# A change to a kernel

A Trainium2 kernel in raw Bass for eight cores. Each change is traced through the code before it is run; then its result is given, and at the end why.

## The inputs

From the reference program:

~~~python
D_MODEL = 1024
BATCH = 8
SEQ = 2048
DEPTH = 2
DEC_BATCH = 128
DEC_SEQ = 1
PAST_LEN = 8192
PAGE_SIZE = 128
N_A_LAYERS = DEPTH // 2
N_B_LAYERS = DEPTH - N_A_LAYERS
N_DENSE = (DEPTH + 1) // 2
N_MOE = DEPTH // 2
CONV_WIDTH = 31
CONV_CTX = CONV_WIDTH - 1
HEAD_DIM = 64
N_HEADS = D_MODEL // HEAD_DIM
N_KV_HEADS = 4
GROUP = N_HEADS // N_KV_HEADS
WINDOW = 128
BLOCK = WINDOW
D_FF = 2816
N_EXPERTS = 8
TOP_K = 2
D_EXPERT = 3584
PLE_DIM = 256
EPS = 1e-6
kernel_name = 'yoco_conformer_swa_sink_moe_decode_step'
def setup_inputs(seed: int = 0) -> dict:
    key = jax.random.key(seed)
    ks = iter(jax.random.split(key, 64))
    f32 = jnp.float32
    def nrm(shape, scale):
        return jax.random.normal(next(ks), shape, f32) * scale
    def gain(shape):
        return 1.0 + nrm(shape, 0.02)
    qd = N_HEADS * HEAD_DIM
    kvd = N_KV_HEADS * HEAD_DIM
    return {
        'x_prompt': nrm((BATCH, SEQ, D_MODEL), 1.0),
        'x_sample': nrm((DEC_BATCH, DEC_SEQ, D_MODEL), 1.0),
        'state_conv': nrm((N_A_LAYERS, DEC_BATCH, CONV_CTX, D_MODEL), 0.5),
        'cache_k': nrm((DEC_BATCH, WINDOW, N_KV_HEADS, HEAD_DIM), 1.0),
        'cache_v': nrm((DEC_BATCH, WINDOW, N_KV_HEADS, HEAD_DIM), 1.0),
        'p_prompt': nrm((DEPTH, BATCH, SEQ, PLE_DIM), 1.0),
        'p_sample': nrm((DEPTH, DEC_BATCH, DEC_SEQ, PLE_DIM), 1.0),
        'norm_mix': gain((DEPTH, D_MODEL)),
        'norm_ffn': gain((DEPTH, D_MODEL)),
        'norm_ple': gain((DEPTH, D_MODEL)),
        'conv_w_pw1': nrm((N_A_LAYERS, D_MODEL, 2 * D_MODEL), D_MODEL ** -0.5),
        'conv_b_pw1': nrm((N_A_LAYERS, 2 * D_MODEL), 0.02),
        'conv_w_dw': nrm((N_A_LAYERS, CONV_WIDTH, D_MODEL), CONV_WIDTH ** -0.5),
        'conv_b_dw': nrm((N_A_LAYERS, D_MODEL), 0.02),
        'conv_ln_g': gain((N_A_LAYERS, D_MODEL)),
        'conv_ln_b': nrm((N_A_LAYERS, D_MODEL), 0.02),
        'conv_w_pw2': nrm((N_A_LAYERS, D_MODEL, D_MODEL), D_MODEL ** -0.5),
        'conv_b_pw2': nrm((N_A_LAYERS, D_MODEL), 0.02),
        'norm_kv': gain((D_MODEL,)),
        'w_k': nrm((D_MODEL, kvd), D_MODEL ** -0.5),
        'w_v': nrm((D_MODEL, kvd), D_MODEL ** -0.5),
        'k_norm': gain((HEAD_DIM,)),
        'w_q': nrm((N_B_LAYERS, D_MODEL, qd), D_MODEL ** -0.5),
        'q_norm': gain((N_B_LAYERS, HEAD_DIM)),
        'sinks': nrm((N_B_LAYERS, N_HEADS), 0.5),
        'w_o': nrm((N_B_LAYERS, qd, D_MODEL), qd ** -0.5),
        'ffn_w_gate': nrm((N_DENSE, D_MODEL, D_FF), D_MODEL ** -0.5),
        'ffn_w_up': nrm((N_DENSE, D_MODEL, D_FF), D_MODEL ** -0.5),
        'ffn_w_down': nrm((N_DENSE, D_FF, D_MODEL), D_FF ** -0.5),
        'moe_w_router': nrm((N_MOE, D_MODEL, N_EXPERTS), D_MODEL ** -0.5),
        'moe_b_router': nrm((N_MOE, N_EXPERTS), 0.01),
        'moe_w_gate': nrm((N_MOE, N_EXPERTS, D_MODEL, D_EXPERT), D_MODEL ** -0.5),
        'moe_w_up': nrm((N_MOE, N_EXPERTS, D_MODEL, D_EXPERT), D_MODEL ** -0.5),
        'moe_w_down': nrm((N_MOE, N_EXPERTS, D_EXPERT, D_MODEL), D_EXPERT ** -0.5),
        'ple_w_gate': nrm((DEPTH, D_MODEL, D_MODEL), D_MODEL ** -0.5),
        'ple_w_proj': nrm((DEPTH, PLE_DIM, D_MODEL), PLE_DIM ** -0.5),
    }
~~~

## The kernel

This version passes the check below. Parts that the changes do not touch are left out, as marked.

~~~python
import numpy as np
import concourse.bass as bass
import concourse.mybir as mybir
from concourse.bass_utils import run_bass_kernel_spmd
F32 = mybir.dt.float32
BF16 = mybir.dt.bfloat16
I32 = mybir.dt.int32
AF = mybir.ActivationFunctionType
ALU = mybir.AluOpType
AX = mybir.AxisListType
NCORES = 8
D = 1024
SEQ = 2048
NS = 16
NT = SEQ + NS
TT = [(0, 512), (512, 512), (1024, 512), (1536, 512), (2048, NS)]
CT = [(b * 128, 128) for b in range(16)] + [(SEQ, NS)]
DFF = 2816
NFB = DFF // 256
DEX = 3584
NEXP = 8
# ... lines 22 to 29 stand in the diff
    q = np.arange(128)[None, :]
    c[:, C_ID:C_ID + 128] = np.eye(128, dtype=np.float32)
    c[:, C_ONESM:C_ONESM + 128] = 1.0 / 1024.0
    c[:, C_ONES:C_ONES + 128] = 1.0
    c[:, C_MC:C_MC + 512] = np.tile((q >= k).astype(np.float32), (1, 4))
    c[:, C_MP:C_MP + 512] = np.tile((k >= q).astype(np.float32), (1, 4))
    for a in range(4):
# ... lines 37 to 42 stand in the diff
class Res:
    __slots__ = ("w", "rs", "excl")
    def __init__(self, excl=False):
        self.w = None
        self.rs = {}
        self.excl = excl
def rl_(n):
    return [Res() for _ in range(n)]
class Sched:
# ... lines 52 to 57 left out
        self.waited = {e: {} for e in self.E}
# ... lines 59 to 69 left out
        self.waited[e][key] = val
    def deps(self, e, r, w):
        need = {}
        for res in r:
            if res.w is not None:
                k, v = res.w
                if v > need.get(k, 0):
                    need[k] = v
        for res in w:
            if res.w is not None:
                k, v = res.w
                if v > need.get(k, 0):
                    need[k] = v
            for k, v in res.rs.items():
                if v > need.get(k, 0):
                    need[k] = v
        for k, v in need.items():
            if k == "pe" and e == "pe":
                continue
            self.wait(e, k, v)
# ... lines 90 to 97 left out
    def op(self, e, fn, r=(), w=(), after=()):
        xr = [x for x in r if x.excl]
        if xr:
            r = [x for x in r if not x.excl]
            w = list(w) + xr
        self.deps(e, r, list(w) + list(after))
        inst = fn(self.E[e])
        self.cnt[e] += 1
        inst.then_inc(self.semh[e], 1)
        self.mark((e, self.cnt[e]), r, w)
    def dma(self, q, out, in_, sem, r=(), w=(), after=()):
        self._sem(sem)
        self.deps(q, r, list(w) + list(after))
        inst = self.E[q].dma_start(out=out, in_=in_)
        self.cnt[sem] += 16
        inst.then_inc(self.semh[sem], 16)
        self.mark((sem, self.cnt[sem]), r, w)
    def dmam(self, q, out, in_, sem, res, r=(), after=()):
        self._sem(sem)
        self.deps(q, r, list(after))
        inst = self.E[q].dma_start(out=out, in_=in_)
        self.cnt[sem] += 16
        inst.then_inc(self.semh[sem], 16)
        self.mark((sem, self.cnt[sem]), r, [res])
    def idma(self, out, oo, in_, io, sem, r=(), w=(), after=()):
        self._sem(sem)
        self.deps("pool", r, list(w) + list(after))
        inst = self.nc.gpsimd.indirect_dma_start(out=out, out_offset=oo, in_=in_, in_offset=io)
        self.cnt[sem] += 16
        inst.then_inc(self.semh[sem], 16)
        self.mark((sem, self.cnt[sem]), r, w)
    def barrier(self, engines=("pe", "act", "dve", "pool", "sp")):
# ... lines 130 to 134 left out
    def finish(self):
        for k in list(self.semh.keys()):
            if k != "sp":
                self.wait("sp", k, self.cnt[k])
def build():
    nc = bass.Bass("TRN2", target_bir_lowering=False)
    S = Sched(nc)
    def din(name, shape):
        return nc.dram_tensor(name, list(shape), F32, kind="ExternalInput").ap()
    def dout(name, shape):
        return nc.dram_tensor(name, list(shape), F32, kind="ExternalOutput").ap()
    x = din("x", [SEQ, D]); xs = din("xs", [NS, D]); sc = din("sc", [NS, 30, D])
# ... lines 147 to 153 stand in the diff
    ffn_gu = din("ffn_gu", [NFB, 128, 4096]); ffn_dn = din("ffn_dn", [NFB, 128, 2048])
    w_r = din("w_r", [D, 8]); b_r = din("b_r", [1, 8])
    moe_gu = din("moe_gu", [NEXP, 14, 128, 4096]); moe_dn = din("moe_dn", [NEXP, 2, 128, 28 * 512])
    plg = din("plg", [2, 128, 8 * D]); plp = din("plp", [2, 128, 2 * D])
    consts = din("consts", [128, NCONST])
    y = dout("y", [SEQ, D]); ys = dout("ys", [NS, D]); convp = dout("convp", [30, D])
    kp = dout("kp", [128, 256]); vp = dout("vp", [128, 256])
    convs = dout("convs", [NS, 30, D]); ks = dout("ks", [NS, 128, 256]); vs = dout("vs", [NS, 128, 256])
# ... lines 162 to 167 stand in the diff
    ARENA = 212800
    arena = nc.alloc_sbuf_tensor("arena", [128, ARENA // 4], F32)
    def size_of(shape, dt):
        n = 2 if dt == BF16 else 4
        for s_ in shape[1:]:
            n *= s_
        return n
    def view(off, shape, dt=F32, p0=0):
        nb_ = size_of(shape, dt)
        assert off % 4 == 0 and nb_ % 4 == 0 and off + nb_ <= ARENA, (off, nb_)
        ap = arena[p0:p0 + shape[0], off // 4:(off + nb_) // 4]
        if dt != F32:
            ap = ap.bitcast(dt)
        if len(shape) == 3:
            ap = ap.rearrange("p (a b) -> p a b", a=shape[1])
        elif len(shape) == 4:
            ap = ap.rearrange("p (a b c) -> p a b c", a=shape[1], b=shape[2])
        return ap
# ... lines 186 to 194 left out
    banks = [nc.alloc_psum_tensor("pb%d" % i, [128, 512], F32) for i in range(8)]
    b_r_ = [Res(excl=True) for _ in range(8)]
    free = list(range(8))
    def tk():
        return free.pop(0)
    def rl(*bs):
        for b in bs:
            free.append(b)
# ... lines 203 to 221 left out
    def mmgroup(bk, ncols, pairs, r, prow=128):
        def fn(e):
            last = None
            for i, (l, rr) in enumerate(pairs):
                last = e.matmul(banks[bk][0:prow, 0:ncols], l, rr, start=(i == 0), stop=(i == len(pairs) - 1))
            return last
        S.op("pe", fn, r=list(r), w=[b_r_[bk]])
    def wl(dst, src, sem, res, after=()):
        S.dma("pool", dst.rearrange("p (a f) -> p a f", f=2048), src.rearrange("p (a f) -> p a f", f=2048), sem, w=[res], after=after)
    cn = Region(206208, ARENA)
    ident, identb = cn([128, 128]), cn([128, 128], BF16)
# ... lines 233 to 240 stand in the diff
    gk, gq, gkq = cn([128, 64]), cn([128, 64]), cn([128, 64])
    epsc = cn([128, 1])
    mhalf = cn([128, 20])
    const_r, par_r, esb_r, gk_r, mh_r = rl_(5)
    B1A, B1G, BDW, LNG, LNB = 0, 8, 16, 24, 32
    def pcol(i):
        return PT[:, i:i + 1]
    HS = [view(b * 4096, [128, D]) for b in range(17)]
    H_r = rl_(17)
    xnF = view(69632, [128, 8, NT], BF16)
    xnF_r = rl_(17)
# ... lines 252 to 257 left out
    def rms_stat(i, blk, nr, src, junk, r, w, after=()):
# ... lines 259 to 263 left out
    def rms_apply(i, blk, nr, dst, src, gain, r, w, after=()):
        S.op("dve", lambda e: e.scalar_tensor_tensor(out=dst, in0=src, scalar=rsd[i][0:nr, blk:blk + 1], in1=gain[0:nr, :], op0=ALU.mult, op1=ALU.mult),
             r=r + [rsd_r[i][blk]], w=w, after=after)
    def tr8(bk, src, nr, r):
# ... lines 268 to 272 left out
        S.op("pe", fx, r=r + [const_r], w=[b_r_[bk]])
    def tr8_out(bk, nr):
        return bfb(bk)[:, :].rearrange("p (c t) -> p c t", c=8)[:, :, 0:nr]
    def gload(dst, src, sem, res, after=()):
        S.dma("sp", dst, src.to_broadcast([128, D]), sem, w=[res], after=after)
    xnT = view(164224, [128, 8, NT], BF16)
    xnT_r = rl_(17)
    sT, sT_r = xnT, [[Res() for _ in TT] for _ in range(8)]
    cb = [view(t * 16384, [128, 8, 512]) for t in range(4)] + [view(65536, [128, 8, NS])]
    cb_r = [rl_(8) for _ in TT]
# ... lines 283 to 290 stand in the diff
    W2 = view(102656, [128, 8, D], BF16)
    b2hl = view(119040, [2, D], BF16)
    b2t = view(121088, [1, D], BF16)
    gF0 = view(123136, [128, D])
    selbc = view(127232, [128, 4, 128])
    cbb = [view(131328 + i * 1024, [128, 512], BF16) for i in range(2)]
    csq = [view(133376 + i * 1024, [128, 512], BF16) for i in range(2)]
    sq = view(67584, [128, 8, NS], BF16)
    xb0 = [view(135424 + i * 2048, [128, D], BF16) for i in range(2)] + [view(114944 + i * 2048, [128, D], BF16) for i in range(2)]
    selbc_r = Res()
# ... lines 301 to 327 stand in the diff
        S.dma("sp", xst[i][0:nr, :], x[c0:c0 + nr, :] if b < 16 else xs[:, :], "xst%d" % i, w=[xst_r[i]])
    S.dma("sp", ident, consts[:, C_ID:C_ID + 128], "c0", w=[const_r])
    gload(g0, norm_mix[0:1, :], "g0", g0_r)
    for b in range(6):
        load_x(b)
# ... lines 333 to 372 stand in the diff
        S.op("pool", lambda e: e.tensor_scalar(out=gkq, in0=gkq, scalar1=0.125, scalar2=None, op0=ALU.mult), w=[gk_r])
        S.op("pool", lambda e: e.tensor_scalar(out=gq, in0=gq, scalar1=0.125, scalar2=None, op0=ALU.mult), w=[gk_r])
    def norm0(b):
        c0, nr = CT[b]
        i, j = b % 6, b % 4
        rms_stat(0, b, nr, xst[i][0:nr, :], xb0[j][0:nr, :], [xst_r[i]], [xb0_r[j]])
        yield
        rms_apply(0, b, nr, xb0[j][0:nr, :], xst[i][0:nr, :], g0, [xst_r[i], g0_r], [xb0_r[j]])
# ... lines 381 to 383 left out
        bk, = yield from get(1)
# ... lines 385 to 399 left out
    def pw1(c, t):
        s0, n = TT[t]
        W = W1[c % 3]
        bA, bG = tk(), tk()
        xr = xnT_r[4 * t:4 * t + 4] if t < 4 else [xnT_r[16]]
        mmgroup(bG, n, [(W[:, 1, kc, :], xnT[:, kc, s0:s0 + n]) for kc in range(8)], r=[W1_r[c % 3]] + xr)
        mmgroup(bA, n, [(W[:, 0, kc, :], xnT[:, kc, s0:s0 + n]) for kc in range(8)], r=[W1_r[c % 3]] + xr)
        ti = ntmp()
# ... lines 408 to 423 stand in the diff
            bk = tk()
            S.op("pe", lambda e: e.transpose(out=banks[bk][0:nr, 0:128], in_=uu[:, 0:nr], identity=ident), r=[ur, const_r], w=[b_r_[bk]])
            S.op("act", lambda e: e.copy(out=cst[t - 3][0:nr, c * 128:(c + 1) * 128], in_=banks[bk][0:nr, 0:128]), r=[b_r_[bk]], w=[cst_r[t - 3]],
                 after=xst_r if c == 0 else [])
            rl(bk)
            if c == 7:
                if t == 3:
                    S.dma("sp", convp[:, :], cst[0][0:30, :], "cst", r=[cst_r[0]])
                else:
# ... lines 433 to 455 stand in the diff
        S.op("dve", lambda e: e.tensor_scalar(out=cbb[k], in0=banks[bC][:, 0:n], scalar1=pcol(BDW + c), scalar2=None, op0=ALU.add), r=[b_r_[bC], par_r], w=[cbb_r[k]])
        S.op("act", lambda e: e.activation(out=csq[k], in_=banks[bC][:, 0:n], func=AF.Square, bias=pcol(BDW + c)), r=[b_r_[bC], par_r], w=[csq_r[k]])
        rl(bC)
    def stats(c, t):
        k = (c * 4 + t) % 2
        ps = slice(32 * t, 32 * t + 32)
# ... lines 462 to 483 stand in the diff
            tick(norm0(nx))
            nx += 1
        if t == 4:
            while live:
                tick()
# ... lines 489 to 497 stand in the diff
    wl(W2.rearrange("p k f -> p (k f)"), w2p, "w2", W2_r, after=xst_r[3:6] + xb0_r[2:4])
    S.dma("pool", b2hl[0:1, :], b_pw2[:, :], "b2", w=[b2_r])
    gload(gF0, norm_ffn[0:1, :], "gF0", gF0_r)
    b2lo_r = Res()
    for h_ in range(2):
        hs = slice(h_ * 512, h_ * 512 + 512)
        S.dma("sp", b2f, b_pw2[:, hs], "b2f", w=[b2lo_r])
        S.op("pool", lambda e: e.tensor_tensor(out=b2t[:, hs], in0=b2f, in1=b2hl[0:1, hs], op=ALU.subtract), r=[b2_r], w=[b2lo_r])
# ... lines 506 to 511 stand in the diff
        S.op("dve", lambda e: e.reciprocal(out=lnR, in_=lnR), w=[tmp_r[0]])
        S.op("dve", lambda e: e.scalar_tensor_tensor(out=lnN, in0=banks[bkM][:, :], scalar=-1.0, in1=lnR, op0=ALU.mult, op1=ALU.mult),
             r=[b_r_[bkM], tmp_r[0]], w=[tmp_r[1]])
        rl(bkM, bkQ)
    def ln_small():
        n = NS
        C, C_r = cb[4], cb_r[4]
        bM, bQ = tk(), tk()
        S.op("act", lambda e: e.copy(out=sq, in_=C), r=C_r, w=[sq_r])
        mmgroup(bM, n, [(onesm, sq[:, c, :]) for c in range(8)], r=[sq_r, par_r])
        S.op("act", lambda e: e.activation(out=sq, in_=C, func=AF.Square), r=C_r, w=[sq_r])
# ... lines 523 to 532 left out
    def ln_out(t, cs):
        s0, n = TT[t]
# ... lines 535 to 537 left out
    def ln_x(t):
        for b in range(4 * t, min(4 * t + 4, 17)):
            c0, nr = CT[b]
            S.dma("sp", HS[b][0:nr, :], x[c0:c0 + nr, :] if b < 16 else xs[:, :], "hx%d" % b, w=[H_r[b]],
                  after=cb_r[t] + ([pcs_r, usf_r, u30_r, sq_r] if b == 16 else []))
    def LN(t):
# ... lines 544 to 547 left out
        for q4 in range(4):
            cs = slice(q4 * 2, q4 * 2 + 2)
            S.op("dve", lambda e: e.tensor_tensor(out=C[:, cs], in0=C[:, cs], in1=banks[bR][:, :].unsqueeze(1).to_broadcast([128, 2, 512]), op=ALU.mult),
                 r=[b_r_[bR]], w=C_r[cs])
            S.op("dve", lambda e: e.tensor_tensor(out=C[:, cs], in0=C[:, cs], in1=banks[bN][:, :].unsqueeze(1).to_broadcast([128, 2, 512]), op=ALU.add),
                 r=[b_r_[bN]], w=C_r[cs])
            if q4 == 3:
                rl(bR, bN)
            ln_out(t, range(q4 * 2, q4 * 2 + 2))
            yield
# ... lines 558 to 564 stand in the diff
        for half in range(2):
            hs = slice(half * 512, half * 512 + 512)
            bk, = yield from get(1)
            def fn(e):
                last = None
                for kc in range(8):
                    e.matmul(banks[bk][0:nr, :], sT[:, kc, c0:c0 + nr], W2[:, kc, hs], start=(kc == 0), stop=False)
                return e.matmul(banks[bk][0:nr, :], ones_b[0:2, 0:nr], b2hl[:, hs], start=False, stop=True)
            S.op("pe", fn, r=[sT_r[c][t] for c in range(8)] + [W2_r, b2_r, par_r], w=[b_r_[bk]])
            S.op("dve", lambda e: e.tensor_tensor(out=HS[b][0:nr, hs], in0=HS[b][0:nr, hs], in1=banks[bk][0:nr, :], op=ALU.add), r=[b_r_[bk]], w=[H_r[b]])
# ... lines 575 to 581 left out
        bk, = yield from get(1)
# ... lines 583 to 594 left out
    bkM, bkQ = tk(), tk()
    for c in range(8):
        if c + 1 < 8:
            diag(c + 1)
            if c + 3 < 8:
                load_w1(c + 3)
# ... lines 601 to 606 stand in the diff
            if c == 7 and t == 2:
# ... lines 608 to 618 stand in the diff
    def load_set(n):
        i = n % 3
# ... lines 621 to 626 stand in the diff
        tick()
    ln_out(4, range(8))
    ln_x(4)
    for t in range(4):
# ... lines 631 to 639 left out
    def fgu(n, fc, t):
        s0, w = TF[t]
        W, _ = sets[n % 3]
        bA, bB = tk(), tk()
# ... lines 644 to 646 left out
        ti = ntmp()
# ... lines 648 to 651 left out
    def fdn(n, b, half):
        c0, nr = CT[b]
        _, Wd_ = sets[n % 3]
        hs = slice(half * 512, half * 512 + 512)
        bk = tk()
# ... lines 657 to 664 left out
    Wg0_r, Wp0_r, gP0_r, xz_r, yz_r, gKV_r, gM1_r, hd0 = rl_(8)
# ... lines 666 to 671 left out
    for n in range(NFB):
# ... lines 673 to 682 left out
        if n == 1:
            S.op("pool", lambda e: e.memset(xz, 0.0), w=[xz_r], after=allsT)
            for e_ in range(NEXP):
                r0 = e_ * ROWS
# ... lines 687 to 705 left out
    sg = [T3([128, 512]) for _ in range(2)]
# ... lines 707 to 723 left out
    G_OF = {b: i for i, l_ in enumerate(GRP) for b in l_}
# ... lines 725 to 747 left out
    slot = [sm([128, 17], I32) for _ in range(2)]
# ... lines 749 to 754 left out
    HD_r = rl_(17)
    scat_r = []
# ... lines 757 to 760 left out
    for en in ("act", "dve", "pool", "sp"):
# ... lines 762 to 765 left out
    def load_p(li, b, dst, res, sem):
        c0, nr = CT[b]
        S.dma("sp", dst[0:nr, :], pp[li, c0:c0 + nr, :] if b < 16 else psm[li, :, :], sem, w=[res])
    def A1(b):
        c0, nr = CT[b]
# ... lines 771 to 776 left out
        bk, = yield from get(1)
        def fp(e):
# ... lines 779 to 786 left out
        bk, = yield from get(1)
# ... lines 788 to 791 left out
        for half in range(2):
            hs = slice(half * 512, half * 512 + 512)
            bA, bB = yield from get(2)
# ... lines 795 to 802 left out
    def A2(b):
        c0, nr = CT[b]
# ... lines 805 to 811 left out
        bk, = yield from get(1)
# ... lines 813 to 816 left out
        bk, = yield from get(1)
# ... lines 818 to 857 left out
        for pr in range(2):
# ... lines 859 to 875 left out
        bk, = yield from get(1)
# ... lines 877 to 891 left out
    def B1(b):
        i3 = POS[b] % 3
        kbs = [b - 1, b] if b > 0 else [b]
        def scores(g):
            pr, gg = g // 2, g % 2
# ... lines 897 to 931 left out
        bk, = yield from get(1)
# ... lines 933 to 948 left out
    def SK():
        S.dma("pool", Kst, ck[:, :, :].rearrange("s k d -> k s d"), "kst", w=[Kst_r], after=H_r[0:6] + xnt_r[1:7] + HD_r[0:6])
        S.dma("pool", Vst, cv[:, :, :].rearrange("s k d -> k s d"), "vst", w=[Vst_r])
        for _ in range(6):
            yield
        for q4 in range(8):
            bk, = yield from get(1)
            def fx(e):
                last = None
                for k in range(4):
                    idx = q4 * 4 + k
                    s_, pr = idx // 2, idx % 2
# ... lines 961 to 967 left out
    def B1s():
        for en in ("act", "dve"):
# ... lines 970 to 972 left out
        def fs(e):
            last = None
            for s_ in range(NS):
                for g in range(4):
                    pr, gg = g // 2, g % 2
# ... lines 978 to 1003 left out
        def fo(e):
# ... lines 1005 to 1025 left out
    def B2(b):
        c0, nr = CT[b]
# ... lines 1028 to 1037 left out
        aft = [HD_r[pv_], H_r[pv_]] if b > 0 else []
# ... lines 1039 to 1042 left out
        bk, = yield from get(1)
# ... lines 1044 to 1047 left out
        bk, = yield from get(1)
# ... lines 1049 to 1056 left out
        nr = 128 if b0 < 16 else NS
# ... lines 1058 to 1062 left out
        for q_, oh in enumerate((oh1, oh2)):
# ... lines 1064 to 1086 left out
        for q_, (oh, ps) in enumerate(((oh1, pos1), (oh2, pos2))):
# ... lines 1088 to 1102 left out
    def load_gu(n, after=()):
# ... lines 1104 to 1108 left out
    def load_wd(e_, h_, q_):
        src = moe_dn[e_, h_].rearrange("p (k f) -> p k f", f=512)[:, q_ * 7:(q_ + 1) * 7, :]
# ... lines 1111 to 1143 left out
    for en in ("act", "dve", "pool", "sp"):
# ... lines 1145 to 1148 left out
    def overflow(cnti, cnt_r):
# ... lines 1150 to 1152 left out
        order = ("pe", "act", "dve", "pool", "sp")
        tab_r = Res()
        S.dma("sp", CNTD[0:1, :], cnti[0:1, :], "cntd", r=[cnt_r], w=[tab_r])
        for en in order:
# ... lines 1157 to 1167 left out
        go = {en: nc.alloc_semaphore("ov_go_" + en) for en in order if en != "sp"}
        def body(ei, row):
# ... lines 1170 to 1215 left out
            for en in order:
                if en != "sp":
                    S2.E[en].sem_inc(done, 1)
# ... lines 1219 to 1222 left out
            for en in order:
                if en != "sp":
                    nc.sync.sem_inc(go[en], 1)
            for en in order:
                if en != "sp":
                    S2.E[en].wait_ge(go[en], 1)
                    S2.E[en].sem_clear(go[en])
        top = nc.values_load(CNTD[0:1, 8:9], min_val=0, max_val=NT,
                             skip_runtime_bounds_check_because="a count of tokens lies in 0..NT")
        with nc.If(top > CAP):
            for en in order:
                for k in list(S.semh.keys()):
                    if k != en and S.cnt[k]:
                        S.E[en].wait_ge(S.semh[k], S.cnt[k])
# ... lines 1237 to 1243 left out
    bC = tk()
# ... lines 1245 to 1251 left out
    xgT_r = [Res() for _ in range(2)]
    hact = [view(122880 + i * 35840, [128, 28, 640], BF16)[:, :, 0:CAP] for i in range(2)]
    hact_r = [[Res() for _ in range(28)] for _ in range(2)]
    xst_ = [view(94208 + i * 2048, [128, D], BF16) for i in range(4)]
    xst_r_ = [Res() for _ in range(4)]
    ysta = [view(57344 + i * 2048, [128, 512]) for i in range(3)]
    ysta_r = [Res() for _ in range(3)]
    sil = [view(63488 + i * 1280, [128, 320]) for i in range(3)]
    sil_r = [Res() for _ in range(3)]
    yi, si_, xi_ = [0], [0], [0]
    ywr = []
    def load_x(e_, blk):
# ... lines 1264 to 1270 stand in the diff
        tr8(bX, xst_[i], 128, [xst_r_[i]])
        S.op("act", lambda e: e.copy(out=xgT[e_ % 2][:, :, blk * 128:(blk + 1) * 128], in_=tr8_out(bX, 128)), r=[b_r_[bX]], w=[xgT_r[e_ % 2]])
        rl(bX)
    def gu_unit(e_, b_, fc):
# ... lines 1275 to 1278 left out
        fi = b_ * 2 + fc
        for hf in range(2):
            cs = slice(hf * HALF, (hf + 1) * HALF)
            bA, bB = tk(), tk()
# ... lines 1283 to 1290 left out
    def dn_group(e_, g):
        h_, blk = g // NB, g % NB
        bk = tk()
# ... lines 1294 to 1302 left out
        r0 = e_ * ROWS + blk * 128
# ... lines 1304 to 1307 left out
    NC_ = 5
    hb = [fr_([128, D]) for _ in range(NC_)]
    pst2 = [fr_([128, 256]) for _ in range(4)]
# ... lines 1311 to 1316 left out
    hb_r, y1_r, y2_r = rl_(NC_), rl_(NC_), rl_(NC_)
    xb_r, xTb_r, pTb2_r = rl_(2), rl_(2), rl_(2)
    pst2_r, sgb_r = rl_(4), rl_(4)
    sgi = [0]
# ... lines 1321 to 1334 stand in the diff
    NG = 2 * NB
    for e_ in range(NEXP + 1):
        g = 0
        xl = []
        for b_ in range(14):
            if e_ == NEXP:
                break
            for fc in range(2):
                gu_unit(e_, b_, fc)
                u = b_ * 2 + fc + 1
# ... lines 1345 to 1372 left out
    for en in ("act", "dve", "pool", "sp"):
        S.deps(en, [], xgT_r + hact_r[0] + hact_r[1])
    def comb_a(blk):
        c0, nr = CT[blk]
        i, j = blk % NC_, blk % 2
        T = G_OF[blk]
        for q_, (yy, yr) in enumerate(((y1, y1_r), (y2, y2_r))):
# ... lines 1380 to 1382 left out
    def comb_b(blk):
        c0, nr = CT[blk]
        i, j = blk % NC_, blk % 2
        rms_apply(0, blk, nr, xb[j][0:nr, :], hb[i][0:nr, :], gpb, [hb_r[i], gpb_r], [xb_r[j]])
    def prep(blk):
        c0, nr = CT[blk]
        j = blk % 2
        bX, bP = tk(), tk()
        def fp(e):
# ... lines 1392 to 1401 left out
    def ple_mm(blk):
        c0, nr = CT[blk]
        j = blk % 2
        for half in range(2):
            hs = slice(half * 512, half * 512 + 512)
            bA, bB = tk(), tk()
# ... lines 1408 to 1424 left out
            rl(bA)
    def ple_out(blk):
        c0, nr = CT[blk]
        i = blk % NC_
        for half in range(2):
            hs = slice(half * 512, half * 512 + 512)
            bB, k = plb[half]
            S.op("dve", lambda e: e.tensor_tensor(out=sgb[k][0:nr, :], in0=sgb[k][0:nr, :], in1=banks[bB][0:nr, :], op=ALU.mult), r=[b_r_[bB]], w=[sgb_r[k]])
# ... lines 1433 to 1439 stand in the diff
    comb_a(0)
    comb_b(0)
    comb_a(1)
    prep(0)
    for blk in range(17):
# ... lines 1445 to 1456 left out
def _core_inputs(inp, c):
    f = np.ascontiguousarray
    m = {
        "x": f(inp["x_prompt"][c]), "xs": f(inp["x_sample"][c * NS:(c + 1) * NS, 0]),
        "sc": f(inp["state_conv"][0, c * NS:(c + 1) * NS]),
        "ck": f(inp["cache_k"][c * NS:(c + 1) * NS].reshape(NS, 128, 256)),
        "cv": f(inp["cache_v"][c * NS:(c + 1) * NS].reshape(NS, 128, 256)),
        "pp": f(inp["p_prompt"][:, c]), "psm": f(inp["p_sample"][:, c * NS:(c + 1) * NS, 0]),
    }
    return m
def _shared_inputs(inp):
    f = lambda a: np.ascontiguousarray(np.asarray(a, dtype=np.float32))
    def pm(w):
        w = np.asarray(w)
        return f(w.reshape(w.shape[0] // 128, 128, w.shape[1]).transpose(1, 0, 2).reshape(128, -1))
# ... lines 1472 to 1478 stand in the diff
        "ffn_gu": f(np.stack([np.asarray(inp["ffn_w_gate"][0]).reshape(8, 128, NFB, 256), np.asarray(inp["ffn_w_up"][0]).reshape(8, 128, NFB, 256)], 0)
                    .transpose(3, 2, 0, 1, 4).reshape(NFB, 128, 4096)),
        "ffn_dn": f(np.asarray(inp["ffn_w_down"][0]).reshape(NFB, 2, 128, D).transpose(0, 2, 1, 3).reshape(NFB, 128, 2048)),
        "w_r": f(inp["moe_w_router"][0]), "b_r": f(inp["moe_b_router"]).reshape(1, 8),
        "moe_gu": f(np.stack([np.asarray(inp["moe_w_gate"][0]).reshape(NEXP, 8, 128, 14, 256), np.asarray(inp["moe_w_up"][0]).reshape(NEXP, 8, 128, 14, 256)], 0)
                    .transpose(1, 4, 3, 0, 2, 5).reshape(NEXP, 14, 128, 4096)),
        "moe_dn": f(np.asarray(inp["moe_w_down"][0]).reshape(NEXP, 28, 128, 2, 512).transpose(0, 3, 2, 1, 4).reshape(NEXP, 2, 128, 28 * 512)),
        "plg": np.stack([pm(inp["ple_w_gate"][i]) for i in range(2)], 0), "plp": np.stack([pm(inp["ple_w_proj"][i]) for i in range(2)], 0),
        "consts": make_consts(),
    }
def kernel(**inputs):
    inp = {k: np.asarray(v) for k, v in inputs.items()}
# ... lines 1491 to 1508 left out
~~~

## The check

Each version is built for the chip and then run in the instruction-level simulator with its race detector on. The run must end, and the outputs must be finite and agree with the reference within bounds. A version can fail by a data race, a semaphore race, a deadlock, NaN or inf, wrong values, a read of memory that it has not written, or a refusal by the build. The simulator fills memory that was never written with NaN and refuses most reads of bytes that still belong to an earlier tile.

## Change 1, to the kernel above

~~~diff
--- before.py
+++ after.py
@@ -22,8 +22,8 @@
 EPS = 1e-6
 CAP = 640
 ROWS = 17 * 128
-C_ID, C_ONESM, C_ONES, C_MC, C_MP, C_SEL4, C_LT, C_I8, C_SB = 0, 128, 256, 384, 896, 1408, 1412, 1540, 1552
-NCONST = 1552 + 512
+C_ID, C_ONESM, C_ONES, C_MC, C_MP, C_SEL4, C_LT, C_I8, C_SB, C_ST = 0, 128, 256, 384, 896, 1408, 1412, 1540, 1552, 2064
+NCONST = 2064 + 32
 def make_consts():
     c = np.zeros((128, NCONST), np.float32)
     k = np.arange(128)[:, None]
@@ -37,6 +37,7 @@
         c[a * 30:(a + 1) * 30, C_SEL4 + a] = 1.0
     for a in range(4):
         c[a * 32, C_SB + a * 128:C_SB + (a + 1) * 128] = 1.0
+    c[:, C_ST:C_ST + 32] = (k % 32 == np.arange(32)[None, :]).astype(np.float32)
     c[:, C_LT:C_LT + 128] = (k < q).astype(np.float32)
     c[:, C_I8:C_I8 + 8] = np.arange(8, dtype=np.float32)[None, :]
     return c
@@ -147,7 +148,7 @@
     ck = din("ck", [NS, 128, 256]); cv = din("cv", [NS, 128, 256])
     pp = din("pp", [2, SEQ, 256]); psm = din("psm", [2, NS, 256])
     norm_mix = din("norm_mix", [2, D]); norm_ffn = din("norm_ffn", [2, D]); norm_ple = din("norm_ple", [2, D]); norm_kv = din("norm_kv", [1, D])
-    w1c = din("w1c", [8, 128, 2048]); vecs = din("vecs", [40, 128]); w_dw = din("w_dw", [31, D])
+    w1c = din("w1c", [8, 128, 2048]); vecs = din("vecs", [128, 48]); wds = din("wds", [128, 256]); w_dw = din("w_dw", [31, D])
     b_pw2 = din("b_pw2", [1, D]); w2p = din("w2p", [128, 8 * D])
     wkv = din("wkv", [128, 8 * 512]); k_norm = din("k_norm", [1, 64])
     wqp = din("wqp", [128, 8 * D]); q_norm = din("q_norm", [1, 64]); sinks = din("sinks", [1, 16]); wop = din("wop", [128, 8 * D])
@@ -162,6 +163,7 @@
     XG = nc.dram_tensor("xg_rows", [NEXP * ROWS, D], BF16).ap()
     YD = nc.dram_tensor("y_rows", [NEXP * ROWS, D], F32).ap()
     HD = nc.dram_tensor("h_rows", [NT, D], F32).ap()
+    UD = [nc.dram_tensor("u_rows%d" % i, [128, 32 + SEQ], BF16).ap() for i in range(2)]
     CNTD = nc.dram_tensor("cnt_row", [1, 9], I32).ap()
     HALF = CAP // 2
     NB = CAP // 128
@@ -233,8 +235,10 @@
     onesm, ones_b = cn([128, 128], BF16), cn([128, 128], BF16)
     maskc, maskp = cn([128, 512], BF16), cn([128, 512], BF16)
     sel4 = cn([128, 4])
-    PT = cn([128, 40])
-    PTw = cn([128, 31, 8])
+    PT = cn([128, 48])
+    PTs = view(200000, [128, 256])
+    id32 = view(201024, [128, 32])
+    z32 = view(201152, [128, 32], BF16)
     esb = cn([128, 16])
     esrep = cn([128, 16, 16])
     brb = cn([128, 8])
@@ -283,8 +287,12 @@
     rg = Region(69632, 102656)
     W1 = [rg([128, 2, 8, 128], BF16) for _ in range(3)]
     W1_r = rl_(3)
-    up = [rg([128, 30 + SEQ + 2], BF16) for _ in range(2)]
-    up_r = [rl_(4) for _ in range(2)]
+    SW = 540
+    St = [view(143616 + i * 4320, [128, 4, SW], BF16) for i in range(3)] + [rg([128, 4, SW], BF16)]
+    St_r = rl_(4)
+    ut = [view(156576 + i * 1024, [128, 512], BF16) for i in range(3)]
+    ut_r = rl_(3)
+    ud_r = [rl_(4) for _ in range(2)]
     xst = [rg([128, D]) for _ in range(3)] + [view(102656 + i * 4096, [128, D]) for i in range(3)]
     xst_r = rl_(6)
     cst, cst_r = xst[0:2], rl_(2)
@@ -301,27 +309,25 @@
     cbb_r, csq_r = rl_(2), rl_(2)
     W2_r, b2_r, gF0_r, sq_r = rl_(4)
     xb0_r = rl_(4)
-    Dg = [view(139520 + i * 7936, [128, 31, 128], BF16) for i in range(2)]
-    Dg_r = [rl_(2) for _ in range(2)]
+    Dg = [view(139520 + i * 2048, [128, 32, 32], BF16) for i in range(2)]
+    Dg_r = rl_(2)
     tmps = [view(156032 + i * 2048, [128, 512]) for i in range(4)]
     tmp_r = rl_(4)
-    tmpi = [0]
+    tmpi, ffn_on = [0], [False]
     def ntmp():
-        i = tmpi[0] % 4
+        i = tmpi[0] % 4 if ffn_on[0] else 2 + tmpi[0] % 2
         tmpi[0] += 1
         return i
     g0 = view(49152, [128, D])
     g0_r = Res()
-    past4, wrep = view(16384, [120, D]), view(20480, [120, D])
-    past_r, wrep_r = Res(), Res()
-    pstg = view(66048, [40, 128])
-    wst = [view(66560 + i * 512, [128, 128]) for i in range(2)]
+    wrep = view(16384, [120, D])
+    past = [view(20480 + i * 4096, [120, D]) for i in range(4)]
+    past_r, wrep_r = rl_(4), Res()
     b2f = view(129280, [1, D // 2])
     usf = [view(69248, [128, NS])]
     u30 = view(69120, [128, 30])
     pcs = view(68608, [128, 8, NS])
-    pcs_r, usf_r, u30_r, pstg_r = rl_(4)
-    wst_r = rl_(2)
+    pcs_r, usf_r, u30_r = rl_(3)
     def load_x(b):
         c0, nr = CT[b]
         i = b % 6
@@ -333,40 +339,30 @@
     S.dma("pool", identb, consts[:, C_ID:C_ID + 128], "c1", w=[const_r])
     S.op("dve", lambda e: e.memset(mhalf, -0.5), w=[mh_r])
     S.op("dve", lambda e: e.memset(epsc, EPS), w=[mh_r])
+    z_r = Res()
+    S.op("dve", lambda e: e.memset(z32, 0.0), w=[z_r])
+    for i in range(4):
+        S.op("dve", lambda e: e.memset(St[i][:, :, SW - 1:SW], 0.0), w=[St_r[i]])
     def load_w1(c):
         wl(W1[c % 3].rearrange("p a k f -> p (a k f)"), w1c[c], "w1_%d" % (c % 3), W1_r[c % 3])
-    for c in range(2):
-        load_w1(c)
-    S.dmam("pool", onesm, consts[:, C_ONESM:C_ONESM + 128], "c2", par_r)
-    S.dmam("pool", ones_b, consts[:, C_ONES:C_ONES + 128], "c2", par_r)
-    S.dmam("pool", maskc, consts[:, C_MC:C_MC + 512], "c2", par_r)
-    S.dmam("pool", maskp, consts[:, C_MP:C_MP + 512], "c2", par_r)
-    load_w1(2)
-    S.dma("act", selbc.rearrange("p a m -> p (a m)"), consts[:, C_SB:C_SB + 512], "selbc", w=[selbc_r])
-    S.dma("act", pstg, vecs[:, :], "pstg", w=[pstg_r])
-    for hi, (j0, j1) in enumerate(((0, 16), (16, 31))):
-        S.dma("act", wst[hi][0:(j1 - j0) * 8, :], w_dw[j0:j1, :].rearrange("j (c p) -> (j c) p", p=128), "wst%d" % hi, w=[wst_r[hi]])
-    S.dmam("act", sel4, consts[:, C_SEL4:C_SEL4 + 4], "c3", wrep_r)
-    for a in range(4):
-        S.dmam("act", wrep[a * 30:(a + 1) * 30, :], w_dw[0:30, :], "c3", wrep_r)
-    S.dma("act", past4, sc[0:4, :, :].rearrange("a j d -> (a j) d"), "past", w=[past_r])
-    S.dmam("act", esb, sinks[0:1, :].to_broadcast([128, 16]), "c4", esb_r)
-    S.dmam("act", brb, b_r[0:1, :].to_broadcast([128, 8]), "c4", esb_r)
-    S.dmam("act", gk, k_norm[0:1, :].to_broadcast([128, 64]), "c5", gk_r)
-    S.dmam("act", gq, q_norm[0:1, :].to_broadcast([128, 64]), "c5", gk_r)
+    load_w1(0)
+    S.dmam("act", PT, vecs[:, :], "c6", par_r)
+    S.dmam("act", PTs, wds[:, :], "c6", par_r)
+    S.dmam("act", id32, consts[:, C_ST:C_ST + 32], "c6", par_r)
+    for i in range(2):
+        S.dma("act", UD[i][:, 0:30], z32[:, 0:30], "uz%d" % i, r=[z_r], w=[ud_r[i][0]])
+    def late_loads():
+        for a in range(4):
+            S.dmam("sp", wrep[a * 30:(a + 1) * 30, :], w_dw[0:30, :], "c3", wrep_r)
+        S.dmam("sp", sel4, consts[:, C_SEL4:C_SEL4 + 4], "c3", wrep_r)
+        for g4 in range(4):
+            S.dma("sp", past[g4], sc[g4 * 4:g4 * 4 + 4, :, :].rearrange("a j d -> (a j) d"), "past%d" % g4, w=[past_r[g4]])
+        S.dma("sp", selbc.rearrange("p a m -> p (a m)"), consts[:, C_SB:C_SB + 512], "selbc", w=[selbc_r])
+        S.dmam("sp", esb, sinks[0:1, :].to_broadcast([128, 16]), "c4", esb_r)
+        S.dmam("sp", brb, b_r[0:1, :].to_broadcast([128, 8]), "c4", esb_r)
+        S.dmam("sp", gk, k_norm[0:1, :].to_broadcast([128, 64]), "c5", gk_r)
+        S.dmam("sp", gq, q_norm[0:1, :].to_broadcast([128, 64]), "c5", gk_r)
     def params():
-        b = tk()
-        S.op("pe", lambda e: e.transpose(out=banks[b][:, 0:40], in_=pstg, identity=ident[0:40, 0:40]), r=[pstg_r, const_r], w=[b_r_[b]])
-        S.op("dve", lambda e: e.tensor_copy(out=PT, in_=banks[b][:, 0:40]), r=[b_r_[b]], w=[par_r])
-        rl(b)
-        for hi, (j0, j1) in enumerate(((0, 16), (16, 31))):
-            nr = (j1 - j0) * 8
-            b = tk()
-            S.op("pe", lambda e: e.transpose(out=banks[b][:, 0:nr], in_=wst[hi][0:nr, :], identity=ident[0:nr, 0:nr]), r=[wst_r[hi], const_r], w=[b_r_[b]])
-            S.op("dve", lambda e: e.tensor_copy(out=PTw[:, j0:j1, :], in_=banks[b][:, 0:nr].rearrange("p (j c) -> p j c", c=8)), r=[b_r_[b]], w=[par_r])
-            rl(b)
-        for i in range(2):
-            S.op("pool", lambda e: e.memset(up[i][:, 0:30], 0.0), w=[up_r[i][0]])
         S.op("act", lambda e: e.activation(out=esb, in_=esb, func=AF.Exp), w=[esb_r])
         S.op("pool", lambda e: e.tensor_copy(out=esrep, in_=esb.unsqueeze(1).to_broadcast([128, 16, 16])), r=[esb_r], w=[esb_r])
         S.op("pool", lambda e: e.tensor_tensor(out=gkq, in0=gk, in1=gq, op=ALU.mult), w=[gk_r])
@@ -408,16 +404,17 @@
         sg = tmps[ti]
         S.op("act", lambda e: e.activation(out=sg[:, 0:n], in_=banks[bG][:, 0:n], func=AF.Sigmoid, bias=pcol(B1G + c)), r=[b_r_[bG], par_r], w=[tmp_r[ti]])
         if t < 4:
-            u = up[c % 2]
-            S.op("dve", lambda e: e.scalar_tensor_tensor(out=u[:, 30 + s0:30 + s0 + n], in0=banks[bA][:, 0:n], scalar=pcol(B1A + c), in1=sg[:, 0:n],
-                                                         op0=ALU.add, op1=ALU.mult), r=[b_r_[bA], tmp_r[ti], par_r], w=[up_r[c % 2][t]])
+            k, pr = (c * 4 + t) % 3, c % 2
+            S.op("dve", lambda e: e.scalar_tensor_tensor(out=ut[k], in0=banks[bA][:, 0:n], scalar=pcol(B1A + c), in1=sg[:, 0:n],
+                                                         op0=ALU.add, op1=ALU.mult), r=[b_r_[bA], tmp_r[ti], par_r], w=[ut_r[k]])
+            S.dma("sp", UD[pr][:, 30 + s0:30 + s0 + n], ut[k], "ud%d%d" % (pr, t), r=[ut_r[k]], w=[ud_r[pr][t]])
         if t >= 3:
             nr = 30 if t == 3 else NS
             uu, ur = (u30, u30_r) if t == 3 else (usf[0], usf_r)
             S.op("dve", lambda e: e.scalar_tensor_tensor(out=uu[:, 0:nr], in0=banks[bA][:, n - nr:n], scalar=pcol(B1A + c), in1=sg[:, n - nr:n],
                                                          op0=ALU.add, op1=ALU.mult), r=[b_r_[bA], tmp_r[ti], par_r], w=[ur])
             if t == 4:
-                S.op("dve", lambda e: e.scalar_tensor_tensor(out=cb[4][:, c, :], in0=uu, scalar=PTw[:, 30, c:c + 1], in1=pcs[:, c, :],
+                S.op("dve", lambda e: e.scalar_tensor_tensor(out=cb[4][:, c, :], in0=uu, scalar=PT[:, 40 + c:41 + c], in1=pcs[:, c, :],
                                                              op0=ALU.mult, op1=ALU.add), r=[ur, pcs_r, par_r], w=[cb_r[4][c]])
                 S.op("dve", lambda e: e.tensor_scalar(out=cb[4][:, c, :], in0=cb[4][:, c, :], scalar1=pcol(BDW + c), scalar2=None, op0=ALU.add),
                      r=[par_r], w=[cb_r[4][c]])
@@ -433,23 +430,33 @@
                     S.dma("sp", convs[:, 29, :], cst[1][0:NS, :], "cst", r=[cst_r[1]])
         rl(bA, bG)
     def diag(c):
-        dg, dr = Dg[c % 2], Dg_r[c % 2]
-        def fdg(e):
-            last = None
-            for j in range(12):
-                last = e.activation(out=dg[:, j, :], in_=identb, func=AF.Copy, scale=PTw[:, j, c:c + 1])
-            return last
-        S.op("act", fdg, r=[const_r, par_r], w=[dr[0]])
-        S.op("dve", lambda e: e.tensor_tensor(out=dg[:, 12:31, :], in0=identb.unsqueeze(1).to_broadcast([128, 19, 128]),
-                                              in1=PTw[:, 12:31, c].unsqueeze(2).to_broadcast([128, 19, 128]), op=ALU.mult), r=[const_r, par_r], w=[dr[1]])
+        S.op("dve", lambda e: e.tensor_tensor(out=Dg[c % 2], in0=id32.unsqueeze(1).to_broadcast([128, 32, 32]),
+                                              in1=PTs[:, c * 32:(c + 1) * 32].unsqueeze(2).to_broadcast([128, 32, 32]), op=ALU.mult), r=[par_r], w=[Dg_r[c % 2]])
+    def stack(c, t):
+        s0, pr = t * 512, c % 2
+        deps = ud_r[pr][max(0, t - 1):t + 1]
+        for s_ in range(4):
+            w_ = SW - (s_ == 3)
+            src = UD[pr][:, s0 + s_:s0 + s_ + w_]
+            dst = St[t][32 * s_:32 * s_ + 32, :, 0:w_]
+            if s_ == 0:
+                S.dma("sp", dst, src.rearrange("(i q) n -> q i n", q=32), "st%d" % t, r=deps, w=[St_r[t]])
+            else:
+                S.dmam("sp", dst, src.rearrange("(i q) n -> q i n", q=32), "st%d" % t, St_r[t], r=deps)
     def conv(c, t):
         s0, n = TT[t]
         bC = tk()
-        u = up[c % 2]
-        mmgroup(bC, n, [(Dg[c % 2][:, j, :], u[:, s0 + j:s0 + j + n]) for j in range(31)], r=Dg_r[c % 2] + up_r[c % 2][max(0, t - 1):t + 1])
+        def fc(e):
+            last = None
+            for m in range(8):
+                for i in range(4):
+                    last = e.matmul(banks[bC][32 * i:32 * i + 32, 0:n], Dg[c % 2][:, i * 8 + m, :], St[t][:, i, 4 * m:4 * m + n],
+                                    start=(m == 0), stop=(m == 7), tile_position=(0, 32 * i))
+            return last
+        S.op("pe", fc, r=[Dg_r[c % 2], St_r[t]], w=[b_r_[bC]])
         aft = []
         if c == 0:
-            aft = [[], [past_r, wrep_r], [], [g0_r]][t]
+            aft = [[], [past_r[0], past_r[1], past_r[2], wrep_r], [past_r[3]], [g0_r]][t]
         S.op("act", lambda e: e.activation(out=cb[t][:, c, :], in_=banks[bC][:, 0:n], func=AF.Identity, bias=pcol(BDW + c)),
              r=[b_r_[bC], par_r], w=[cb_r[t][c]], after=aft)
         k = (c * 4 + t) % 2
@@ -462,22 +469,20 @@
         S.op("pe", lambda e: e.matmul(banks[bkM][ps, :], onesm[:, 0:32], cbb[k], start=(c == 0), stop=(c == 7), tile_position=(0, 32 * t)), r=[cbb_r[k], par_r], w=[b_r_[bkM]])
         S.op("pe", lambda e: e.matmul(banks[bkQ][ps, :], onesm[:, 0:32], csq[k], start=(c == 0), stop=(c == 7), tile_position=(0, 32 * t)), r=[csq_r[k], par_r], w=[b_r_[bkQ]])
     def history(g4):
-        S.op("dve", lambda e: e.tensor_tensor(out=past4, in0=past4, in1=wrep, op=ALU.mult), r=[wrep_r], w=[past_r])
+        S.op("dve", lambda e: e.tensor_tensor(out=past[g4], in0=past[g4], in1=wrep, op=ALU.mult), r=[wrep_r], w=[past_r[g4]])
         bk = tk()
         def fh(e):
             last = None
             for c in range(8):
-                last = e.matmul(banks[bk][:, c * 4:c * 4 + 4], past4[:, c * 128:(c + 1) * 128], sel4[0:120, :], start=True, stop=True)
+                last = e.matmul(banks[bk][:, c * 4:c * 4 + 4], past[g4][:, c * 128:(c + 1) * 128], sel4[0:120, :], start=True, stop=True)
             return last
-        S.op("pe", fh, r=[past_r, wrep_r], w=[b_r_[bk]])
+        S.op("pe", fh, r=[past_r[g4], wrep_r], w=[b_r_[bk]])
         S.op("dve", lambda e: e.tensor_copy(out=pcs[:, :, g4 * 4:g4 * 4 + 4], in_=banks[bk][:, 0:32].rearrange("p (c s) -> p c s", c=8)), r=[b_r_[bk]], w=[pcs_r])
         rl(bk)
-        if g4 < 3:
-            S.dma("act", past4, sc[g4 * 4 + 4:g4 * 4 + 8, :, :].rearrange("a j d -> (a j) d"), "past", w=[past_r])
     for b in range(6):
         tick(norm0(b))
-    params()
     diag(0)
+    load_w1(1)
     nx = 6
     for t in range(5):
         while nx < 17 and nx < 4 * t + 8:
@@ -489,9 +494,19 @@
         else:
             for _ in range(2):
                 tick()
+        if t == 2:
+            late_loads()
+        if t == 4:
+            for g4 in range(4):
+                history(g4)
         pw1(0, t)
-        if t < 4:
-            history(t)
+        if 1 <= t < 4:
+            stack(0, t - 1)
+    load_w1(2)
+    S.dmam("pool", onesm, consts[:, C_ONESM:C_ONESM + 128], "c2", par_r)
+    S.dmam("pool", ones_b, consts[:, C_ONES:C_ONES + 128], "c2", par_r)
+    S.dmam("pool", maskc, consts[:, C_MC:C_MC + 512], "c2", par_r)
+    S.dmam("pool", maskp, consts[:, C_MP:C_MP + 512], "c2", par_r)
     S.dma("act", ks[:, 0:127, :], ck[:, 1:128, :], "d2d")
     S.dma("act", vs[:, 0:127, :], cv[:, 1:128, :], "d2d")
     S.dma("act", convs[:, 0:29, :], sc[:, 1:30, :], "d2d")
@@ -506,6 +521,8 @@
     S.dma("sp", b2hl[1:2, :], b2t, "b2l", r=[b2lo_r], w=[b2_r])
     lnR, lnN = tmps[0], tmps[1]
     def ln_stat():
+        for en in ("act", "dve"):
+            S.deps(en, [], St_r[2:3] + ut_r)
         S.op("act", lambda e: e.activation(out=tmps[2], in_=banks[bkM][:, :], func=AF.Square), r=[b_r_[bkM]], w=[tmp_r[2]])
         S.op("dve", lambda e: e.tensor_tensor(out=tmps[2], in0=banks[bkQ][:, :], in1=tmps[2], op=ALU.subtract), r=[b_r_[bkQ]], w=[tmp_r[2]])
         S.op("act", lambda e: e.activation(out=lnR, in_=tmps[2], func=AF.Sqrt, bias=epsc[:, 0:1]), r=[mh_r, tmp_r[2]], w=[tmp_r[0]])
@@ -558,7 +575,7 @@
         ln_x(t)
     xbF = [view(201984 + i * 2048, [128, D], BF16) for i in range(2)]
     xbF_r = rl_(2)
-    early = W1_r + up_r[0] + up_r[1] + cst_r + xst_r
+    early = W1_r + St_r[3:4] + cst_r + xst_r
     def PW2(b):
         c0, nr = CT[b]
         t = b // 4
@@ -601,6 +618,10 @@
         for t in range(4):
             if c + 1 < 8:
                 pw1(c + 1, t)
+            if t == 0:
+                stack(c, 3)
+            elif c + 1 < 8:
+                stack(c + 1, t - 1)
             conv(c, t)
             if t > 0:
                 stats(c, t - 1)
@@ -608,11 +629,13 @@
                 ln_small()
         if c + 1 < 8:
             pw1(c + 1, 4)
+        if c == 0:
+            params()
         stats(c, 3)
     ln_stat()
     sets = [[view(o, [128, 2, 8, 256], BF16), view(o + 8192, [128, 2, 1024], BF16)] for o in (143744, 131456, 119168)]
     gu_r3, dn_r3 = rl_(3), rl_(3)
-    set_old = [Dg_r[0] + Dg_r[1], [sq_r, b2lo_r, selbc_r] + xb0_r + cbb_r + csq_r + Dg_r[0], [b2_r, b2lo_r, gF0_r, selbc_r] + cbb_r]
+    set_old = [St_r[0:3] + tmp_r[0:1], [sq_r, b2lo_r, selbc_r] + xb0_r + cbb_r + csq_r + Dg_r + St_r[0:1], [b2_r, b2lo_r, gF0_r, selbc_r] + cbb_r]
     hactF = [view(102656 + i * 8256, [128, 2, NT], BF16) for i in range(2)]
     TF = [(0, 413), (413, 413), (826, 413), (1239, 413), (1652, 412)]
     hF_r = [[[Res() for _ in TF] for _ in range(2)] for _ in range(2)]
@@ -621,6 +644,7 @@
         aft = set_old[i] if n < 3 else []
         wl(sets[i][0].rearrange("p a k f -> p (a k f)"), ffn_gu[n], "fgu%d" % i, gu_r3[i], after=aft)
         wl(sets[i][1].rearrange("p a f -> p (a f)"), ffn_dn[n], "fdn%d" % i, dn_r3[i], after=aft)
+    ffn_on[0] = True
     load_set(0)
     tick(LN(0))
     while live:
@@ -1264,7 +1288,7 @@
         i = xi_[0] % 4
         xi_[0] += 1
         r0 = e_ * ROWS + blk * 128
-        S.dma("sp", xst_[i], XG[r0:r0 + 128, :], "xld%d" % i, r=scat_r + [hd0], w=[xst_r_[i]])
+        S.dma("sp", xst_[i], XG[r0:r0 + 128, :], "hd%d" % i, r=scat_r + [hd0], w=[xst_r_[i]])
         return i
     def tr_x(e_, blk, i):
         bX = tk()
@@ -1321,14 +1345,14 @@
     def fetch_h(blk):
         c0, nr = CT[blk]
         i = blk % NC_
-        S.dma("sp", hb[i][0:nr, :], HD[c0:c0 + nr, :], "fh%d" % i, r=[HD_r[blk]], w=[hb_r[i]], after=xgT_r + hact_r[0])
-        load_p(1, blk, pst2[blk % 4], pst2_r[blk % 4], "fp%d" % (blk % 4))
+        S.dma("sp", hb[i][0:nr, :], HD[c0:c0 + nr, :], "xst%d" % i, r=[HD_r[blk]], w=[hb_r[i]], after=xgT_r + hact_r[0])
+        load_p(1, blk, pst2[blk % 4], pst2_r[blk % 4], "hx%d" % (5 + blk % 4))
     def fetch_y(blk):
         c0, nr = CT[blk]
         i = blk % NC_
         T = G_OF[blk]
         for q_, (yy, yr) in enumerate(((y1, y1_r), (y2, y2_r))):
-            S.idma(yy[i][0:nr, :], None, YD[:, :], bass.IndirectOffsetOnAxis(ap=slot[q_][0:nr, blk:blk + 1], axis=0), "fy%d%d" % (q_, i),
+            S.idma(yy[i][0:nr, :], None, YD[:, :], bass.IndirectOffsetOnAxis(ap=slot[q_][0:nr, blk:blk + 1], axis=0), "scat%d" % (q_ * 5 + i),
                    r=[slot_r[q_][T], yz_r] + ywr, w=[yr[i]])
     for blk in range(NB):
         tr_x(0, blk, load_x(0, blk))
@@ -1433,7 +1457,7 @@
             rl(bB)
             S.op("dve", lambda e: e.tensor_tensor(out=hb[i][0:nr, hs], in0=hb[i][0:nr, hs], in1=sgb[k][0:nr, :], op=ALU.add), r=[sgb_r[k]], w=[hb_r[i]])
         dst = y[c0:c0 + nr, :] if blk < 16 else ys[:, :]
-        S.dma("sp", dst, hb[i][0:nr, :], "fo%d" % i, r=[hb_r[i]])
+        S.dma("sp", dst, hb[i][0:nr, :], "hx%d" % i, r=[hb_r[i]])
     for blk in range(3):
         fetch_h(blk)
         fetch_y(blk)
@@ -1472,7 +1496,10 @@
     return {
         "norm_mix": f(inp["norm_mix"]), "norm_ffn": f(inp["norm_ffn"]), "norm_ple": f(inp["norm_ple"]), "norm_kv": f(inp["norm_kv"]).reshape(1, D),
         "w1c": f(np.asarray(inp["conv_w_pw1"][0]).reshape(8, 128, 2, 8, 128).transpose(3, 1, 2, 0, 4).reshape(8, 128, 2048)),
-        "vecs": f(np.concatenate([np.asarray(inp[k][0]).reshape(-1, 128) for k in ("conv_b_pw1", "conv_b_dw", "conv_ln_g", "conv_ln_b")], 0)),
+        "vecs": f(np.concatenate([np.asarray(inp[k][0]).reshape(-1, 128) for k in ("conv_b_pw1", "conv_b_dw", "conv_ln_g", "conv_ln_b")]
+                                 + [np.asarray(inp["conv_w_dw"][0])[30].reshape(8, 128)], 0).T),
+        "wds": f(np.concatenate([np.asarray(inp["conv_w_dw"][0]), np.zeros((1, D), np.float32)], 0)
+                 .reshape(8, 4, 8, 4, 32).transpose(1, 4, 2, 3, 0).reshape(128, 256)),
         "w_dw": f(inp["conv_w_dw"][0]), "b_pw2": f(inp["conv_b_pw2"]).reshape(1, D), "w2p": pm(inp["conv_w_pw2"][0]),
         "wkv": pm(np.concatenate([np.asarray(inp["w_k"]), np.asarray(inp["w_v"])], 1)), "k_norm": f(inp["k_norm"]).reshape(1, 64),
         "wqp": pm(inp["w_q"][0]), "q_norm": f(inp["q_norm"]).reshape(1, 64), "sinks": f(inp["sinks"]).reshape(1, 16), "wop": pm(inp["w_o"][0]),
~~~

### Trace

1. Hunks in order.
- Constants gain C_ST, 32 columns of `k % 32 == n`.
- `vecs` becomes [128, 48]; `wds` [128, 256] is new; DRAM scratch `UD[0..1]` [128, 2080] bf16 is new.
- `PT` grows to 48 columns, `PTw` goes; `PTs`, `id32`, `z32` sit at 200000–201216.
- `up` goes; `St` (4), `ut` (3), `ud_r` arrive; `Dg` shrinks; `ntmp` is limited to tmps 2 and 3; `past` has four buffers.
- Loads are reordered, `late_loads` is new, `params` is trimmed and moved.
- `pw1` stores to UD; `diag` and `conv` are rewritten, `stack` is new; history moves to t == 4.
- `ln_stat` gains waits; `early` and `set_old` change.
- MoE semaphores are renamed to hd, xst, hx, scat.
- Host packing changes.

2. Weight packing. `wds` reshapes [32, 1024] to (m, s, c, i, q), where tap = 4m+s and channel = 128c+32i+q. The transpose (1,4,2,3,0) gives partition 32s+q and column 32c+8i+m. `diag` takes `PTs[:, c*32:(c+1)*32]`, so `Dg[:, i*8+m, q']` is id32 times w[4m+s, 128c+32i+q']. The indices agree. `vecs` has 16+8+8+8 = 40 rows plus 8 of tap 30, transposed; `PT[:, 40 + c]` is tap 30 of block c.

3. Stack values. `"(i q) n -> q i n"` with q=32 puts UD row 32i+q on partition 32s+q, slot i, shifted by s. `St[t][:, i, 4*m:4*m+n]` then gives u at s0+4m+s+n. Summing 128 rows yields four taps per matmul, and eight matmuls give 32 taps, the last of weight zero. The old loop read column s0+j+n, the same column.

4. Is anything unwritten read? For m=7 the slice is 28..539. Partitions 96–127 receive 539 columns; column 539 there comes from `memset(St[i][:, :, SW - 1:SW], 0.0)`, and no later stack touches it. In UD for t=3, s=2, the read is 1538..2077; pw1 writes 30..2077 and `uz` writes 0..29. For t=0, s=2 the read ends at 541, the last column of pw1 t=0, so `ud_r[pr][0:1]` suffices. At t=1 the range 512..1053 needs t=0 and t=1, and the slice gives both.

5. Can UD be overwritten while a stack reads it? First trip: pw1(0,0) waits on `uz0` through `ud_r[0][0]`. stack(0,0..2) are emitted in the opening loop at t=1..3, and stack(0,3) at c=0, t=0. Middle: pw1(c+2,t) waits on the readers in `ud_r[pr][t]`, namely stack(c,t) and stack(c,t+1), both emitted earlier. Last: c=7 issues stack(7,3) only; stack(7,0..2) came at c=6. `ut` slots go (4c+t)%3, and the DVE waits on each slot's UD store.

6. Are the shared `st%d` counts sound? Four DMAs add 64. The s_=0 DMA waits on SP for the old `St_r.w`, its full count, and for the PE readers; the other three follow it on SP. The PE waits for the full total, so no partial sum satisfies it. stack(c+1,0) is emitted after conv(c,0), so the reader is registered.

7. Conv on the PE. Output is `banks[bC][32*i:32*i+32]`, K=128, `tile_position=(0, 32*i)`, bf16 operands. Four accumulations are interleaved in one bank. The Trainium skill's PSUM page says a first matmul clears bits over the bank × quadrants written, and groups in different quadrants are independent; i selects a quadrant. Different column tiles may share a bank. Matmuls complete in order, so the increment on the last covers all 32.

8. Space. Dg ends at 139520+4096 = 143616. St[0..2] run to 156576 and ut to 159648. These overlap tmps[0] (156032–158080) and tmps[1] (158080–160128). Until `ffn_on`, ntmp yields 2 or 3 (from 160128). `ln_stat` writes tmps 0 and 1 only after act and dve wait on `St_r[2:3] + ut_r`. Set 0 spans 143744–156032, covered by `St_r[0:3]`; set 1 ends at 143744, over Dg and the first 128 bytes of St[0], both listed. In `rg`, 12288+4320+12288 bytes end at 98528, below 102656, and `early` names St[3].

9. Does par_r lose its c6 write? The later c2 loads replace `par_r.w`, so later readers wait on c2 only. The act engine has waited on c6 at the sigmoid of pw1(0,0), and dve at diag(0); the PE reads only onesm and ones_b, which c2 loads. Both come before the c2 loads in the code, so the hole does not open.

10. past[0..2] lie in 20480–32768 inside cb[1], past[3] at 32768 inside cb[2], wrep at 16384. The `aft` list for t=1 and t=2 names exactly those. Late loads at t == 2 precede history at t == 4, which precedes pw1(0,4), the reader of `pcs`. params runs after c4 and c5 and waits through `esb_r` and `gk_r`. W1(1) and W1(2) load before their first use.

11. Reused semaphores: could an old hd wait be met by a new load? Each wait takes the accumulated total. SP's repeated loads into `xst_[i]` wait for later hd values than HD_r's, so fetch_h, after the expert loop, asks for less. SP has waited on `scat_r` at load_x. The hx and xst loads were consumed much earlier. fetch_y on scat0..9 is also waited at its total. The engine waits before the expert loop are left out.

12. What lies at 200000–201216 otherwise, and how ln_small uses its temporaries, is left out. xnT ends at 197248 and xbF begins at 201984, so the printed neighbours are clear.

13. No fault follows from the printed lines. The riskiest new access is the write of lnR and lnN over St[2] and ut; `S.deps(en, [], St_r[2:3] + ut_r)` closes it. The forecast is a pass, with the unseen tenants near 200000 and the temporaries of ln_small as the remaining doubt.

Verdict before the run: it passes the check (chance of passing: 78 in 100).

### Result

The version passed the check. It also gave the right result on a Trainium2 chip.

## Why change 1 passed

A near version failed with a data race:

~~~text
RaceCondition: Single-core race (core 0)
READ(u_rows0) without proper synchronization with prior op WRITE(u_rows0) that updates sem_ud01 to 16, but this READ only waited on sem_ud01 >= 0. Both are SDMA packets (numbered per (queue, engine) ring, over the whole run, in the order their producers registered them): prior is packets on HWDGE queue of SP (qSPDynamicHW) engines 0,1,2,3,4,5,6,7,8,9,10,11,12,13,14,15 (#20 on engine 0); current is packets on HWDGE queue of SP (qSPDynamicHW) engines 0,1,2,3,4,5,6,7,8,9,10,11,12,13,14,15 (#24 on engine 0): the two DMAs spray these bytes over their engines differently (or the simulator does not k [cut]
[cut]
~~~

From that version to this one:

~~~diff
--- before.py
+++ after.py
@@ -342,4 +342,6 @@
     z_r = Res()
     S.op("dve", lambda e: e.memset(z32, 0.0), w=[z_r])
+    for i in range(4):
+        S.op("dve", lambda e: e.memset(St[i][:, :, SW - 1:SW], 0.0), w=[St_r[i]])
     def load_w1(c):
         wl(W1[c % 3].rearrange("p a k f -> p (a k f)"), w1c[c], "w1_%d" % (c % 3), W1_r[c % 3])
@@ -350,5 +352,4 @@
     for i in range(2):
         S.dma("act", UD[i][:, 0:30], z32[:, 0:30], "uz%d" % i, r=[z_r], w=[ud_r[i][0]])
-        S.dma("act", UD[i][:, 30 + SEQ:32 + SEQ], z32[:, 0:2], "uz%d" % (2 + i), r=[z_r], w=[ud_r[i][3]])
     def late_loads():
         for a in range(4):
@@ -436,6 +437,6 @@
         deps = ud_r[pr][max(0, t - 1):t + 1]
         for s_ in range(4):
-            src = UD[pr][:, s0 + s_:s0 + s_ + SW] if s0 + s_ + SW <= 32 + SEQ else UD[pr][:, s0 + s_:32 + SEQ]
-            w_ = min(SW, 32 + SEQ - s0 - s_)
+            w_ = SW - (s_ == 3)
+            src = UD[pr][:, s0 + s_:s0 + s_ + w_]
             dst = St[t][32 * s_:32 * s_ + 32, :, 0:w_]
             if s_ == 0:
~~~

The tightest place is the edge between two UD column blocks. For t = 0, `deps` holds only `ud_r[pr][0]`, whose store fills columns 30..541. With `w_ = SW - (s_ == 3)`, the shift-3 copy reads 3..541 and stops there.

The near version took 540 columns for every shift, so s_ = 3 read 3..542. Column 542 is the first column stored by pw1(0,1) under `ud01`. stack(0,0) is emitted just after that store on SP and never waits on it: hence "READ(u_rows0)", `sem_ud01` to 16, waited ">= 0". The message does not name the column, but from the printed code no other read of UD[0] fits. The rule is on the skill's DMA page, and the message shows such a pair on the SP queue: a DMA's read is not ordered after an earlier DMA's write by sharing its queue; a wait on the completion semaphore orders them.

The shorter copy leaves column 539 of partitions 96–127 undelivered, while the m = 7 matmul still reads 28..539. The added memset of `St[i][:, :, SW - 1:SW]` fills it. The weight there is zero, but the matmul would still read memory that was never written (not run).

The trace in hindsight. Step 4 decided it: it closed both the block edge ("the last column of pw1 t=0") and the short column with its memset, though it worked the edge on s = 2, and s = 3 ends at 541 as well. Step 11 rests partly on engine waits that are left out, and step 12 on unseen tenants near 200000 and the temporaries of `ln_small`; step 6 relies on the unprinted `mark`. The pass settles these doubts for the simulator, and the chip run gave the right result.

To carry over. When shifted windows are copied out of a DRAM buffer stored in blocks, compute the last column of the largest shift and check that the waited stores cover it; if the copy is shortened, find who writes the column the matmul still reads.
